# A change to a kernel

A Trainium2 kernel in raw Bass. Each change is traced through the code before it is run; then its result is given, and at the end why.

## The inputs

From the reference program:

~~~python
D_MODEL = 1024
BATCH = 1
SEQ = 256
DEPTH = 2
GRID_W = 64
CTX_LEN = 256
N_MOD = 9
SC_WIDTH = 512
SC_KSIZE = 3
ML_HEADS = 4
ML_DQK = 128
ML_DV = 256
ML_CHUNK = 64
ML_QK_W = ML_HEADS * ML_DQK
ML_V_W = ML_HEADS * ML_DV
DA_HEADS = 4
DA_HALF = 64
DA_DV = 2 * DA_HALF
DA_QK_W = DA_HEADS * 2 * DA_HALF
DA_V_W = DA_HEADS * DA_DV
Q_BLOCK = 128
ROPE_BASE = 10000.0
FFN_HIDDEN = 2816
ALPHA = (2 * DEPTH) ** 0.25
BETA = (8 * DEPTH) ** -0.25
LN_EPS = 1e-5
kernel_name = 'hybrid_conv_mlstm_diffattn_prefix_block'
_drawn_inputs = setup_inputs
def setup_inputs(seed: int = 0) -> dict:
    key = jax.random.key(seed)
    ks = iter(jax.random.split(key, 32))
    def nrm(shape, s):
        return jax.random.normal(next(ks), shape, jnp.float32) * s
    n_in = sum(mixer_split_sizes())
    f_off = 3 * SC_WIDTH + 2 * ML_QK_W + 2 * ML_V_W + 2 * ML_HEADS
    forget_bias = jnp.tile(jnp.linspace(3.0, 6.0, ML_HEADS, dtype=jnp.float32), 2)
    return {
        'x': nrm((BATCH, SEQ, D_MODEL), 1.0),
        'c': nrm((BATCH, D_MODEL), 1.0),
        'ctx': nrm((BATCH, CTX_LEN, D_MODEL), 1.0),
        'c_ctx': nrm((D_MODEL,), 1.0),
        'w_ada': nrm((DEPTH, D_MODEL, N_MOD * D_MODEL), 0.5 * D_MODEL ** -0.5),
        'b_ada': nrm((DEPTH, N_MOD * D_MODEL), 0.02),
        'ln_g': 1.0 + nrm((DEPTH, 3, D_MODEL), 0.02),
        'ln_b': nrm((DEPTH, 3, D_MODEL), 0.02),
        'ffn1_up': nrm((DEPTH, D_MODEL, 2 * FFN_HIDDEN), D_MODEL ** -0.5),
        'ffn1_down': nrm((DEPTH, FFN_HIDDEN, D_MODEL), BETA * FFN_HIDDEN ** -0.5),
        'ffn2_up': nrm((DEPTH, D_MODEL, 2 * FFN_HIDDEN), D_MODEL ** -0.5),
        'ffn2_down': nrm((DEPTH, FFN_HIDDEN, D_MODEL), BETA * FFN_HIDDEN ** -0.5),
        'w_in': nrm((DEPTH, D_MODEL, n_in), D_MODEL ** -0.5),
        'b_in': nrm((DEPTH, n_in), 0.02).at[:, f_off:f_off + 2 * ML_HEADS].add(forget_bias),
        'conv_w': nrm((DEPTH, SC_KSIZE, SC_WIDTH), SC_KSIZE ** -0.5),
        'w_sc': nrm((DEPTH, SC_WIDTH, D_MODEL), BETA * SC_WIDTH ** -0.5),
        'w_ml': nrm((DEPTH, ML_V_W, D_MODEL), BETA * ML_V_W ** -0.5),
        'w_da': nrm((DEPTH, DA_V_W, D_MODEL), BETA * DA_V_W ** -0.5),
        'w_o': nrm((DEPTH, D_MODEL, D_MODEL), BETA * D_MODEL ** -0.5),
        'lam_q1': nrm((DEPTH, DA_HALF), 0.1),
        'lam_k1': nrm((DEPTH, DA_HALF), 0.1),
        'lam_q2': nrm((DEPTH, DA_HALF), 0.1),
        'lam_k2': nrm((DEPTH, DA_HALF), 0.1),
        'da_norm_g': 1.0 + nrm((DEPTH, DA_DV), 0.02),
    }
def setup_inputs(seed=0):
    import zlib
    import numpy as np
    out = dict(_drawn_inputs(seed))
    spreads = {}
    factors = {'lam_q1': 3.371, 'lam_k1': 8.0, 'lam_q2': 8.0, 'lam_k2': 8.0, 'da_norm_g': 45.346}
    for name, (base, spread) in spreads.items():
        noise = np.random.default_rng([zlib.crc32(name.encode()), seed]).standard_normal(out[name].shape)
        drawn = base * np.exp(spread * noise) if base else spread * noise
        out[name] = jnp.asarray(drawn.astype(out[name].dtype))
    for name, factor in factors.items():
        out[name] = (out[name] * factor).astype(out[name].dtype)
    return out
~~~

## The kernel

This version passes the check below. Parts that the changes do not touch are left out, as marked.

~~~python
import math
import numpy as np
import concourse.bass as bass
from concourse import mybir
F32 = mybir.dt.float32
F32R = mybir.dt.float32r
ACT = mybir.ActivationFunctionType
ALU = mybir.AluOpType
AXX = mybir.AxisListType.X
P = 128
D = 1024
KD = D // P
SEG = 256
TOK = 2 * SEG
TT = TOK // P
DEPTH = 2
# ... lines 17 to 19 left out
MG_COL = 4608
# ... lines 21 to 23 left out
DA_HALF = 64
ALPHA = (2 * DEPTH) ** 0.25
# ... lines 26 to 45 left out
assert ADA_OF[1, "up0"] + ADA_UP == ADA_OF[1, "down0"] == DEPTH * ADA_BLOCKS - ADA_DOWN[1]
NORMS = 3 * DEPTH
# ... lines 48 to 70 left out
def before(n, count, first=1):
# ... lines 72 to 118 left out
def evacuation_order(order, layer, vector):
# ... lines 120 to 123 left out
    for h in range(HEADS):
        if layer == DEPTH - 1:
# ... lines 126 to 131 left out
ORDERS = [proj_order(layer) for layer in range(DEPTH)]
# ... lines 133 to 147 left out
def attention_units(layer):
    tiles = range(2 if layer == DEPTH - 1 else 0, TT)
    return [(head, t, range(2 if t < 2 else 4)) for t in tiles for head in range(HEADS)], 16 * layer
# ... lines 151 to 172 left out
GATE_ORDERS = [gate_order(layer) for layer in range(DEPTH)]
GATE_KN = {"gs": KD, "gm": KD, "gd": KD, "sc": 4, "ml": 8, "da": 4}
GATE_CHUNKS = [[step for step in order if step[0] in GATE_KN] for order in GATE_ORDERS]
assert [len(a) for a in GATE_CHUNKS] == [6 * KD] * DEPTH
# ... lines 177 to 188 left out
def bases():
    out, r, a, d = {}, 0, 4, 4
    for layer in range(DEPTH):
# ... lines 192 to 203 left out
LATE = BASES[DEPTH - 1, "gate"][0]
assert LATE % RAW == 0
FIRST_SLOT = {2: RAW_LATE, 3: RAW_LATE + 1}
def raw_place(base, c, i=0, step=0):
# ... lines 208 to 215 left out
    before = LATE // RAW - 1 if slot < RAW else 0
# ... lines 217 to 230 left out
def build(nc, x, c, ctx, c_ctx, w_ada, b_ada, ln_g, ln_b, ffn1_up, ffn1_down, ffn2_up, ffn2_down,
          w_in, b_in, conv_w, w_sc, w_ml, w_da, w_o, lam_q1, lam_k1, lam_q2, lam_k2, da_norm_g,
          consts, out):
# ... lines 234 to 247 left out
    con = at("con", [P, 1154], F32)
    ident, mask_f, mask_b = con[:, 0:128], con[:, 128:256], con[:, 256:384]
    rot_w, mean_w = con[:, 384:512], con[:, 512:640]
    rope_cos, rope_sin = con[:, 640:896], con[:, 896:1152]
    cols = at("cols", [P, 4, P], F32)
    mods = at("mods", [P, DEPTH * MODT, 2], F32)
# ... lines 254 to 264 left out
    neg_lam = at("neg_lam", [P, DEPTH], F32)
    lam_e = at("lam_e", [P, DEPTH, 2], F32)
    gate_bias = at("gate_bias", [P, DEPTH], F32)
    small = at("small", [P, 16], F32)
# ... lines 269 to 275 left out
    KB = 1024
# ... lines 277 to 281 left out
    x_in = at("x_in", [P, TT, D], F32, region)
    rows = at("rows", [P, 4, P], F32, region + 16 * KB)
# ... lines 284 to 286 left out
    lam_in = at("lam_in", [P, DEPTH, 4, DA_HALF], F32, region + 20 * KB)
    lam_p = at("lam_p", [P, DEPTH, 2, DA_HALF], F32, region + 22 * KB)
# ... lines 289 to 364 left out
    def down_kn(c, apart=False):
        return len((LAST_K if apart else DOWN_K)[c % 4])
    def split_room(r):
        if is_apart(r):
            return last_chunks(APART[r][0]) + 4 - 4 * KD
        if is_apart(r - SPLIT):
            return r - 2 * SPLIT + 1
        return r - SPLIT + 1
    ps = [nc.alloc_psum_tensor(f"ps{i}", [P, 512], F32) for i in range(8)]
    mean_of, spread_of = (ps[6], ps[4]), (ps[7], ps[5])
    LAST_DOWN = (4, 5)
    def sem(name):
# ... lines 377 to 383 stand in the diff
        sem(n) for n in ("cs_split", "stage_hi_done", "stage_lo_done", "stage_used"))
    zeroed = sem("zeroed")
    rows_turned, cols_ready, cs_ready, lam_dot, lam_exp = (
        sem(n) for n in ("rows_turned", "cols_ready", "cs_ready", "lam_dot", "lam_exp"))
    x_turned, hi_done, lo_done, chunk_used, evac_act, evac_dve = (
        sem(n) for n in ("x_turned", "hi_done", "lo_done", "chunk_used", "evac_act", "evac_dve"))
    ada_copied, ada_done, ada_ev, g_hi_done, g_ready, sum_done = (
        sem(n) for n in ("ada_copied", "ada_done", "ada_ev", "g_hi_done", "g_ready", "sum_done"))
    ada_in = [sem(f"ada_in{i}") for i in range(2)]
    ada_mul, ada_turned, ada_totalled = (sem(n) for n in ("ada_mul", "ada_turned", "ada_totalled"))
    ln_pivot, ln_pivot_out, ln_cent, ln_sq, ln_added, ln_rest = (
        sem(n) for n in ("ln_pivot", "ln_pivot_out", "ln_cent", "ln_sq", "ln_added", "ln_rest"))
    ln_cols, ln_mean, ln_var, ln_std, ln_inverse, ln_spread, ln_xn, half_done = (
        sem(n) for n in ("ln_cols", "ln_mean", "ln_var", "ln_std", "ln_inverse", "ln_spread", "ln_xn", "half_done"))
    cols_mod, u_hi_done, u_ready, h_ready = (sem(n) for n in ("cols_mod", "u_hi_done", "u_ready", "h_ready"))
    yf_ready, y_hi_done, y_ready = (sem(n) for n in ("yf_ready", "y_hi_done", "y_ready"))
    v_turned, v_placed, rot_done, rope_done = (sem(n) for n in ("v_turned", "v_placed", "rot_done", "rope_done"))
    wg_ready, mg_done, gate_act, gate_dve, gate_turn = (
        sem(n) for n in ("wg_ready", "mg_done", "gate_act", "gate_dve", "gate_turn"))
    ng_ready, s_ready, e_ready, pw_ready = (sem(n) for n in ("ng_ready", "s_ready", "e_ready", "pw_ready"))
    num_ready, hsum_ready, h_turned, ht_ready = (sem(n) for n in ("num_ready", "hsum_ready", "h_turned", "ht_ready"))
    sc_ready, smax_ready, p_ready, wgt_ready, wgt_turned, wt_ready, o_ready, o_copied, o_sq = (
        sem(n) for n in ("sc_ready", "smax_ready", "p_ready", "wgt_ready", "wgt_turned", "wt_ready",
                         "o_ready", "o_copied", "o_sq"))
    o_std, o_scaled, o_turned, yda_f, yda_h, yda_ready = (
        sem(n) for n in ("o_std", "o_scaled", "o_turned", "yda_f", "yda_h", "yda_ready"))
    ada_summed = sem("ada_summed")
    z_part, z_sum, z_hi_done, z_ready = (sem(n) for n in ("z_part", "z_sum", "z_hi_done", "z_ready"))
    gate_abs = sem("gate_abs")
    out_turned, out_ready, out_done = (sem(n) for n in ("out_turned", "out_ready", "out_done"))
    wg_cleared = sem("wg_cleared")
    dve_chain = sem("dve_chain")
    act_chain = sem("act_chain")
# ... lines 417 to 422 left out
    def t0_of(layer, x_only=True):
        return SEG if layer == DEPTH - 1 and x_only else 0
# ... lines 425 to 427 left out
        layer, i = (n - 1) // 3, (n - 1) % 3
# ... lines 429 to 437 left out
        layer, i = (n - 1) // 3, (n - 1) % 3
# ... lines 439 to 461 left out
    def proj_done(layer, n):
# ... lines 463 to 465 left out
        return (evac_act, a0 + a + 1) if EVAC_ENGINE[kind] == "act" else (evac_dve, d0 + d + 1)
# ... lines 467 to 469 left out
    def gate_free(layer, n):
# ... lines 471 to 474 left out
        return (evac_act, a0 + gate_nth(step) + 1) if step[0] in SIGMOIDS else (evac_dve, d0 + gate_nth(step) + 1)
    SIGMOIDS = ("gs", "gm", "gd")
    def as_rows(a):
        return a.rearrange("(r p) -> r p", p=P)
    VECTOR_ROWS = [(as_rows(c_ctx), 3, 60, 8), (c.rearrange("a (r p) -> (a r) p", p=P), 3, 68, 8)]
    for layer in range(DEPTH):
        VECTOR_ROWS += [(as_rows(b_ada[layer]), layer, 0, 72), (as_rows(b_in[layer, 0:MG_COL]), 2, 72 * layer, 36),
                        (as_rows(b_in[layer, MG_COL + 16:N_IN]), *((2, 36) if layer == 0 else (3, 0)), 36)]
    VECTOR_ROWS += [(ln_g.rearrange("l i (r p) -> (l i r) p", p=P), 0, 72, 48),
                    (ln_b.rearrange("l i (r p) -> (l i r) p", p=P), 1, 72, 48),
                    (conv_w.rearrange("l t (r p) -> (l t r) p", p=P), 3, 36, 24), (da_norm_g, 3, 76, 2)]
    block = nc.Block()
# ... lines 487 to 499 stand in the diff
                sp.dma_start(stage[:, 4 * b + j, :].rearrange("p (k n) -> p k n", k=2),
                             ada_v[0, :, 2 * j:2 * j + 2, b * BLOCK:(b + 1) * BLOCK]).then_inc(stage_in[b][j], 16)
        def load(place, src, kt_n):
            slot, _, split_before = place
            wait(sp, lo_done, split_before)
            sp.dma_start(raw_tiles(slot, kt_n), src).then_inc(raw_in[slot], 16)
        def ada_load(stage2, block, j, layer, first_column):
            wait(sp, ada_mul, 16 * (block - 4) + 4 * j - 4)
            sp.dma_start(stage2[:, j % 2, :].rearrange("p (k n) -> p k n", k=2),
                         ada_v[layer, :, 2 * j:2 * j + 2, bass.ds(first_column, BLOCK)]).then_inc(ada_in[j % 2], 16)
        def columns(a, first, column):
            return a[:, :, first:][:, :, bass.ds(column, P)]
        def up(layer, f):
# ... lines 513 to 516 left out
            def body(i):
                has = block is not None and (not isinstance(i, int) or begin <= i < begin + ADA_UP)
                if has:
                    ada_layer = (block - begin + (i if isinstance(i, int) else PEELED)) // ADA_BLOCKS
                    nth = i - begin + (block - ADA_BLOCKS * ada_layer)
                    ada_column = BLOCK * (nth if isinstance(i, int) else sp.snap(nth))
                    early = isinstance(i, int) and begin == i == 1
                for q in range(4):
                    load(raw_place(base, q, i, 4), columns(src, q // 2 * P + q % 2 * FH, 2 * i * P), KD)
                    if has and early:
                        if q == RAW - 1:
                            sp.wait_ge(lo_done, 4)
                            for j in range(4):
                                ada_load(ada_in_up, block, j, ada_layer, ada_column)
                    elif has:
                        if isinstance(i, int) and q == 0:
                            sp.wait_ge(chunk_used, base + 1)
                        ada_load(ada_in_up, block - begin + i, q, ada_layer, ada_column)
            body(0)
            if base == 0:
                sp.dma_start(con[:, P:1152], consts[:, P:1152]).then_inc(const_rest, 16)
            if f == 0:
                wait(sp, chunk_used, BASES[layer, "up0"][0])
                sp.dma_start(wg_in[:, :, :], w_in[layer, :, MG_COL:MG_COL + 16].rearrange("(k p) n -> p k n", p=P)
# ... lines 541 to 543 left out
            with sp.Fori(PEELED, UP_BODIES - 1) as i:
                body(i)
            body(UP_BODIES - 1)
        def down(layer, f):
# ... lines 548 to 550 left out
            def body(i):
                ada = block is not None and isinstance(i, int) and i < ADA_DOWN[layer]
                for q in range(8):
                    ks = (LAST_K if is_apart(base + 8 * i + q) else DOWN_K)[q % 4]
                    load(raw_place(base, q, i, 8), columns(src[:, ks[0]:ks[-1] + 1, :], q // 4 * P, 2 * i * P), len(ks))
                    if ada and q >= 4:
                        if q == 4:
                            sp.wait_ge(g_ready, KF * (2 * layer + f + 1))
# ... lines 559 to 561 left out
        def mixer(layer):
# ... lines 563 to 570 left out
            if base == LATE:
                sp.wait_ge(lo_done, LATE)
                sp.wait_ge(h_ready, KD * 5)
            for n, (kind, k) in enumerate(GATE_CHUNKS[layer]):
# ... lines 575 to 586 left out
            run(sp, KD // 4, body_o)
        for layer in range(DEPTH):
            up(layer, 0)
            down(layer, 0)
            mixer(layer)
            up(layer, 1)
            down(layer, 1)
        for q in range(2):
            for s in range(2):
                sp.wait_ge(out_ready, 2 * q + s + 1)
                sp.dma_start(out[0, s * P:(s + 1) * P, q * 512:(q + 1) * 512], y_out[:, s, q * 512:(q + 1) * 512]
                             ).then_inc(out_done, 16)
# ... lines 599 to 608 stand in the diff
                if d >= 4:
                    pe.wait_ge(evac_act if d % 2 == 0 else evac_dve, (d - 4) // 2 + 1)
                for t in range(TT):
                    m = pe.transpose(ps[d % 4][:, t * P:(t + 1) * P], x_in[:, t, d * P:(d + 1) * P], ident)
                m.then_inc(x_turned, 1)
        def ada_turn(block, bank, rows_n, pick):
            pe.wait_ge(ada_copied, block + 1)
            for t in range(4):
                m = pe.matmul(ps[bank][:, 2 * t:2 * t + 2], ada_row[0:rows_n, t * P:(t + 1) * P], pick,
# ... lines 618 to 626 stand in the diff
                pe.wait_ge(stage_lo_done, n + 1)
                for e in range(2):
                    own = slice(e * BLOCK, (e + 1) * BLOCK)
                    pe.matmul(ps[4 + b][0:4, :], cs4[:, 2 * j + e, :], stage_hi[:, n % 4, own], start=(j + e == 0), stop=False)
                    m = pe.matmul(ps[4 + b][0:4, :], cs4[:, 2 * j + e, :], stage_lo[:, n % 4, own], start=False,
                                  stop=False)
                m.then_inc(stage_used, 1)
            if b == 3:
                ada_turn(2, 6, 4, pick)
            pe.wait_ge(stage_in[b][3], 16)
            for e in range(2):
                m = pe.matmul(ps[4 + b][0:4, :], cs_wide[:, 6 + e, :], stage[:, 4 * b + 3, e * BLOCK:(e + 1) * BLOCK],
# ... lines 639 to 643 left out
        def ada_columns(block):
# ... lines 645 to 649 left out
            for s in range(2):
                for t in range(4):
                    m = pe.transpose(ps[4 + s][:, t * P:(t + 1) * P], ada_acc[s][:, t * P:(t + 1) * P], ident)
            m.then_inc(ada_turned, 1)
        def chunk(r, slot, bank, parts, cols_of, first=True, last=True, ready=None, signal=chunk_used,
                  after_k=None, then=None):
            pe.wait_ge(lo_done, r + 1)
            for n, (a_hi, a_lo) in enumerate(parts):
# ... lines 658 to 676 left out
        def statistics(n, order):
# ... lines 678 to 680 left out
            for t, tok in enumerate(halves_of(seg)):
                pe.matmul(spread_of[order][:, t:t + 1], scr[5][:, tok], one, start=True, stop=True)
            pe.wait_ge(ln_added, added_before(n) + branch_index(n, KD - 1, order))
            for t, tok in enumerate(halves_of(seg)):
# ... lines 685 to 687 left out
        def spread(n, order):
            _, seg = seg_order(n)[order]
            pe.wait_ge(ln_inverse, segs_before(n) + order + 1)
            for t, tok in enumerate(halves_of(seg)):
                m = pe.matmul(spread_of[order][:, tok], stat[:, order, 6 + t:7 + t].to_broadcast([P, P]), ident,
                              start=True, stop=True)
            m.then_inc(ln_spread, 1)
        def interleaved(base, n):
            orders = seg_order(n)[0:1] if n == 4 else seg_order(n)
            items = [(order, seg, k) for order, (_, seg) in enumerate(orders) for k in range(KD)]
            for step in range(len(items) + LAG[3]):
                for q in range(4):
# ... lines 700 to 703 left out
                    if nth == 0:
                        pe.wait_ge(lo_done, base + q + 1)
                        if n and is_wo(n):
                            pe.wait_ge(evac_dve, branch_done(n, 4 + q, len(orders) - 1))
# ... lines 708 to 720 left out
        def up(layer, f, n):
# ... lines 722 to 725 left out
            if n == 0:
                pe.wait_ge(evac_act, a0)
                pe.wait_ge(evac_dve, d0)
            interleaved(base, n)
            def body(i):
                for q in range(4):
                    pe.wait_ge(evac_act if q % 2 == 0 else evac_dve, (a0 if q % 2 == 0 else d0) - 1 + 2 * i + q // 2)
# ... lines 733 to 735 left out
            if n == 0:
                pe.wait_ge(const_rest, 16)
# ... lines 738 to 742 left out
        def down(layer, f):
# ... lines 744 to 746 left out
            pe.wait_ge(evac_act, a0 - 1)
            pe.wait_ge(evac_dve, d0 - 1)
# ... lines 749 to 754 left out
            def body(i):
                for q in range(8):
                    if isinstance(i, int) and i == 0 and q < 4:
                        pe.wait_ge(g_ready, KF * (2 * layer + f) + DOWN_K[q][-1] + 1)
                    if q % 4 == 0:
                        pe.wait_ge(evac_dve, d0 - 1 + 2 * i + q // 4)
# ... lines 761 to 768 left out
            pe.wait_ge(evac_dve, d0 - 1 + 2 * i)
            if len(segs) == 2:
                for q in range(8):
                    if q == 4:
                        pe.wait_ge(evac_dve, d0 - 1 + 2 * i + 1)
# ... lines 774 to 782 left out
            else:
# ... lines 784 to 787 left out
                pe.wait_ge(evac_dve, d0 - 1 + 2 * i + 1)
# ... lines 789 to 806 left out
        def turn_v(layer, v):
            kind, i = ("mv", v) if v < 8 else ("dv", v - 8)
            pe.wait_ge(evac_act, BASES[layer, "proj"][1] + PLANS[layer][kind, i][2] + 1)
# ... lines 810 to 815 left out
            for t in range(TT):
                m = pe.transpose(ps[value_bank(v)][:, t * P:(t + 1) * P], scr[4 + v % 2][:, t * P:(t + 1) * P], ident)
            m.then_inc(v_turned, 1)
        def rope(layer, i):
            kind = ("dq", i) if i < 4 else ("dk", i - 4)
            pe.wait_ge(evac_act, BASES[layer, "proj"][1] + PLANS[layer][kind][2] + 1)
# ... lines 822 to 825 left out
        def gates(layer):
            pe.wait_ge(wg_ready, layer + 1)
            for k in range(KD):
                pe.wait_ge(u_ready, u_count(3 * layer + 1, 1, k))
                for n, (w, a) in enumerate(((wg_hi, u_hi), (wg_hi, u_lo), (wg_lo, u_hi))):
# ... lines 831 to 833 left out
        def gates_turn(layer):
            pe.wait_ge(gate_dve, layer + 1)
            pe.wait_ge(v_placed, 12 * layer + 8)
            for t in range(TT):
                m = pe.transpose(ps[7][:, t * P:(t + 1) * P], gt[0][:, t * P:(t + 1) * P], ident)
            m.then_inc(gate_turn, 1)
        def ml_scores(layer, head, s):
            t0 = t0_of(layer)
            u = HEADS * layer + head
            if s == 0:
# ... lines 844 to 846 left out
                for n in range(2):
                    own, row = slice(64 * n, 64 * n + 64), 64 * n + head
                    m = pe.matmul(ps[4 + n][:, t0:TOK], ident[own, row:row + 1].to_broadcast([64, P]),
# ... lines 850 to 852 left out
                pe.wait_ge(evac_act, a0 + PLANS[layer]["mq", head][2] + 1)
                pe.wait_ge(evac_dve, d0 + PLANS[layer]["mk", head][3] + 1)
# ... lines 855 to 858 left out
        def turn_h(layer, head, t):
# ... lines 860 to 863 left out
            for e in range(2):
                m = pe.transpose(ps[4 + e][:, t * P:(t + 1) * P], hs[:, t % 2, e * P:(e + 1) * P], ident)
            m.then_inc(h_turned, 1)
        def ml_numerator(layer, head, t):
# ... lines 868 to 874 left out
            for n, w in enumerate("fb"):
# ... lines 876 to 892 left out
        def turn_weights(layer, v):
# ... lines 894 to 898 left out
            for k in units[v][2]:
                m = pe.transpose(ps[TURN_BANK][:, k * P:(k + 1) * P], wgt[:, k * P:(k + 1) * P], ident)
# ... lines 901 to 910 left out
        def attention_outputs(layer):
# ... lines 912 to 914 left out
            for head in range(HEADS):
                pe.wait_ge(o_scaled, HEADS * layer + head + 1)
                for t in range(t0_of(layer) // P, TT):
                    m = pe.transpose(ps[TURN_O_BANK[head]][:, t * P:(t + 1) * P], oda[:, t, head, :], ident)
# ... lines 919 to 933 left out
        def mixer(layer):
# ... lines 935 to 963 left out
            if len(segs) == 2:
                for e in range(4):
                    pe.wait_ge(evac_dve, d0 + 1 + e)
                    part(e, 1, segs[0][1], half_done)
                for e in range(4):
                    pe.wait_ge(evac_dve, branch_done(n, 4 + e, 0))
# ... lines 970 to 975 left out
            else:
                for e in range(4):
                    pe.wait_ge(evac_dve, d0 + 1 + e)
# ... lines 979 to 981 left out
        for layer in range(DEPTH):
# ... lines 983 to 987 left out
        for q in range(2):
            pe.wait_ge(h_ready, KD * 6 + 4 * (q + 1))
            for s in range(2):
                n = 2 * q + s
                for k in range(4):
                    m = pe.transpose(ps[n][:, k * P:(k + 1) * P], h[:, 4 * q + k, SEG + s * P:SEG + (s + 1) * P], ident)
                m.then_inc(out_turned, 1)
    @block.scalar
    def _(act):
        chain = [0]
        def link(ins):
# ... lines 999 to 1004 stand in the diff
            act.wait_ge(raw_in[raw_slot], landed)
            hi, _, whole = split_views(r, slot, raw_slot, kn)
            act.activation(hi, whole, ACT.Copy).then_inc(hi_done, 1)
        def ahead(base, c, i=0, step=0, kn=KD):
            r = base + c + SPLIT
            if isinstance(i, int) and r + step * i >= CHUNKS:
                return
# ... lines 1012 to 1017 stand in the diff
        def stage_high(b):
            for j in range(3):
                n = 3 * b + j
# ... lines 1021 to 1042 stand in the diff
            s, seg = seg_order(n)[order]
            for k in ks:
                if k == 0 and order == 0:
                    act.wait_ge(cols_mod, n + 1)
                item, done = ITEM_OF[k], u_count(n, order, 0) - 1
                if n:
                    act.wait_ge(ln_xn, xn_count(n, order, k))
                if item >= 3:
                    act.wait_ge(u_ready, done + item - 1)
                elif order:
                    act.wait_ge(u_ready, done - 1 if item < 2 else done)
                act.activation(u32_of(n, k), h[:, k, seg], ACT.Identity, scale=mod_a[:, k, s:s + 1],
# ... lines 1055 to 1064 left out
        def squares(n, ks, order=0):
            for k in ks:
# ... lines 1067 to 1069 left out
                else:
                    act.wait_ge(evac_dve, branch_done(n, k, order))
# ... lines 1072 to 1074 left out
                else:
                    t, dst = seg_order(n)[order][1], scr[1]
                    earlier = own - 1
                if k and earlier > 0:
                    act.wait_ge(ln_added, added_before(n) + earlier)
                act.activation(dst[:, t], h[:, k, t], ACT.Square).then_inc(ln_sq, 1)
        def pivot_out(n):
            t = slice(norm_t0(n), TOK)
            act.wait_ge(ln_pivot, n)
            act.activation(scr[3][:, t], ps[6][:, t], ACT.Copy, scale=KD / pivot_tiles(n)).then_inc(ln_pivot_out, 1)
        def deviation(n, order):
            act.wait_ge(ln_var, segs_before(n) + order + 1)
# ... lines 1087 to 1094 stand in the diff
            block = ADA_OF.get((layer, f"up{f}"))
            begin = ADA_BEGIN.get((layer, f"up{f}"))
            n = 3 * layer + 2 * f
            def body(i):
                for q in range(4):
                    ahead(base, q, i, 4)
                    act.wait_ge(chunk_used, base + q + 1 + 4 * i)
                    if q % 2 == 0:
                        act.wait_ge(evac_dve, d0 - 1 + 2 * i + q // 2)
                        act.activation(scr[q // 2][:, t0:TOK], ps[q][:, t0:TOK], ACT.Silu).then_inc(evac_act, 1)
                    else:
                        act.wait_ge(evac_dve, d0 + 1 + 2 * i + q // 2)
                        act.activation(g_hi[:, 2 * i + q // 2, t0:TOK], scr[2 + q // 2][:, t0:TOK], ACT.Copy
                                       ).then_inc(g_hi_done, 1)
                    if q == 2 and block is not None and (not isinstance(i, int) or begin <= i < begin + ADA_UP):
                        ada_totals(block - begin + i)
# ... lines 1111 to 1116 stand in the diff
            body(UP_BODIES - 1)
        def ada_totals(block):
            act.wait_ge(ada_turned, block - 3)
            wait(act, ada_ev, block)
            for s in range(2):
                for t in range(4):
                    own = ps[4 + s][:, t * P:(t + 1) * P]
                    m = act.activation(own, own, ACT.Copy, accum_out=ada_total[:, t, s:s + 1])
            m.then_inc(ada_totalled, 1)
        def down(layer, f):
            base = BASES[layer, f"down{f}"][0]
            block = ADA_OF.get((layer, f"down{f}"))
# ... lines 1129 to 1149 left out
            if two:
# ... lines 1151 to 1168 left out
                if f:
                    silu_table()
# ... lines 1171 to 1175 left out
        def split_y(y, src, hi, k, t0):
            act.wait_ge(yf_ready, y + 1)
            act.activation(hi[:, k, t0:TOK], src[:, t0:TOK], ACT.Copy).then_inc(y_hi_done, 1)
        def proj(layer, step):
# ... lines 1180 to 1193 left out
            if kind == "cg":
# ... lines 1195 to 1197 left out
                if i:
                    act.wait_ge(evac_dve, d0 + PLANS[layer]["sx", i - 1][3] + 1)
# ... lines 1200 to 1213 left out
            act.activation(dst, ps[PROJ_BANK[n]][:, t0:TOK], func, bias=bias, scale=0.5 if kind == "mo" else 1.0
                           ).then_inc(evac_act, 1)
        def gates(layer, part):
            if part == 0:
                act.wait_ge(mg_done, layer + 1)
                act.wait_ge(gate_in, 16 * 4 * DEPTH)
                act.activation(gt[1][:, :], ps[6][:, :], ACT.Identity, bias=gate_bias[:, layer:layer + 1]
                               ).then_inc(gate_act, 1)
            elif part == 1:
                act.wait_ge(gate_abs, layer + 1)
                link(act.activation(gt[3][64:128, :], gt[3][64:128, :], ACT.Exp, scale=-1.0))
                act.activation(gt[3][64:128, :], gt[3][64:128, :], ACT.Ln, bias=1.0).then_inc(gate_act, 1)
        def ml_gates(layer):
            act.wait_ge(gate_turn, layer + 1)
            turned = ps[7][:, :].rearrange("p (t n) -> p t n", t=TT)
            act.activation(am[:, :, :], turned, ACT.Copy).then_inc(gate_act, 1)
            act.activation(nam[:, :, :], turned[:, :, 0:64], ACT.Copy, scale=-1.0).then_inc(gate_act, 1)
            act.activation(em[:, :, :], turned[:, :, 64:128], ACT.Exp, scale=-1.0).then_inc(gate_act, 1)
        def ml_scores(layer, head, s):
# ... lines 1233 to 1238 left out
            for n in range(2):
# ... lines 1240 to 1243 left out
                for b, e in found:
                    cuts = [(b, e)]
                    if diag is not None and b <= diag * P < e:
# ... lines 1247 to 1249 left out
                        m = act.activation(xt[:, n, own], xt[:, n, own], ACT.Exp, scale=-1.0)
                        cuts = [(b, diag * P), ((diag + 1) * P, e)]
                    for cb, ce in cuts:
                        if cb < ce:
                            m = act.activation(xt[:, n, cb:ce], ps[4 + n][:, cb:ce], ACT.Exp,
                                               bias=am[:, s, row:row + 1])
                m.then_inc(e_ready, 1)
        def ml_turned(layer, head):
            t0 = t0_of(layer)
            act.wait_ge(h_turned, nth_out(layer, head, TT - 1) + 1)
            for e in range(2):
                m = act.activation(ht[:, 2 * head + e, t0:TOK], ps[4 + e][:, t0:TOK], ACT.Copy, scale=0.5)
            m.then_inc(ht_ready, 1)
        def probabilities(layer, v):
# ... lines 1264 to 1266 left out
            for j in range(2):
                act.wait_ge(smax_ready, 2 * (u0 + v) + j + 1)
                act.activation(prob[j][:, 0:nk], ps[SCORE_BANK + j][:, 0:nk], ACT.Exp,
                               scale=DA_HALF ** -0.5, bias=att[:, v % 2, j:j + 1],
                               accum_out=att[:, v % 2, 2 + j:3 + j]).then_inc(p_ready, 1)
        def weights(layer, v):
# ... lines 1273 to 1278 left out
            act.activation(wgt_t[:, 0:nk], ps[TURN_BANK][:, 0:nk], ACT.Copy).then_inc(wt_ready, 1)
# ... lines 1280 to 1286 left out
        def head_deviations(layer):
# ... lines 1288 to 1290 left out
            act.activation(ssq[:, first:TT, :], ssq[:, first:TT, :], ACT.Sqrt, scale=1.0 / P, bias=small[:, 0:1]
                           ).then_inc(o_std, 1)
        def attention_high(layer):
# ... lines 1294 to 1296 left out
            for head in range(HEADS):
                act.wait_ge(yda_f, 4 * layer + head + 1)
                act.activation(yda_hi[:, head, t0:TOK], yda_whole[:, head, t0:TOK], ACT.Copy).then_inc(yda_h, 1)
        def gated_chunk(layer, step):
# ... lines 1301 to 1304 left out
            if kind in SIGMOIDS:
                act.wait_ge(chunk_used, base + n + 1)
                if kind == "gs":
                    wait(act, evac_dve, d0 + k - 1 if k >= 2 else 0)
                    if k < 2:
                        act.wait_ge(rope_done, 8 * (layer + 1))
                elif kind == "gm":
                    act.wait_ge(*((evac_dve, d0 + KD + k - 1) if k < 2 else (z_part, KD * layer + k - 1)))
# ... lines 1313 to 1322 left out
                act.activation(gate_temp(step)[:, t0:TOK], ps[n % 4][:, t0:TOK], ACT.Tanh, scale=0.5,
                               bias=cols[:, ct, cc:cc + 1]).then_inc(evac_act, 1)
            elif kind == "da":
                act.wait_ge(z_sum, KD * layer + k + 1)
                act.activation(z_hi[:, k, t0:TOK], gate_temp(step)[:, t0:TOK], ACT.Copy).then_inc(z_hi_done, 1)
        def mixer(layer):
            t0 = t0_of(layer)
            for step in evacuation_order(ORDERS[layer], layer, vector=False):
                if step[0] == "mq" and layer == DEPTH - 1:
# ... lines 1332 to 1386 left out
                squares(n, (6, 7), 0)
                deviation(n, 0)
                ahead(base, 2, 1, 4)
                modulate(n, 0, (0, 1))
                ahead(base, 3, 1, 4)
                modulate(n, 0, range(2, KD))
            silu_table()
        act.wait_ge(evac_act, 4)
        act.wait_ge(evac_dve, 4)
        modulate(0, 0, (0, 1))
        split(2, 2, raw_place(2, 0))
        modulate(0, 0, (2, 3))
# ... lines 1399 to 1407 stand in the diff
            mixer(layer)
            up(layer, 1)
            down(layer, 1)
        for q in range(2):
            for s in range(2):
                act.wait_ge(out_turned, 2 * q + s + 1)
                act.activation(y_out[:, s, q * 512:(q + 1) * 512], ps[2 * q + s][:, :], ACT.Copy
                               ).then_inc(out_ready, 1)
    @block.gpsimd
    def _(pool):
        for layer in range(DEPTH):
            pool.wait_ge(chunk_used, BASES[layer, "down0"][0] + 4 * KD)
# ... lines 1420 to 1422 left out
    def _(dve):
# ... lines 1424 to 1433 left out
            dve.wait_ge(dve_chain, value)
        def split(r, slot, place, kn=KD):
            dve.wait_ge(hi_done, r + 1)
            wait(dve, chunk_used, split_room(r))
            hi, lo, whole = split_views(r, slot, place[0], kn)
            dve.tensor_tensor(lo, whole, hi.bitcast(F32), ALU.subtract).then_inc(lo_done, 1)
        def ahead(base, c, i=0, step=0, kn=KD):
            r = base + c + SPLIT
            if isinstance(i, int) and r + step * i >= CHUNKS:
                return
            split(r + step * i, r % SPLIT, raw_place(base, c + SPLIT, i, step), kn)
        dve.memset(gate_bias[:, :], 0.0).then_inc(zeroed, 1)
# ... lines 1446 to 1451 stand in the diff
        def ada_copy(block):
            dve.wait_ge(ada_summed, block + 1)
            wait(dve, ada_done, block)
            dve.tensor_copy(ada_row[:, :], ps[4 + block][0:4, :]).then_inc(ada_copied, 1)
        def ada_place(block, layer, total):
            first = 4 * block - layer * MODT
            m0 = 4 * block
            if isinstance(block, int):
                bias, dst = cols[:, layer, first:first + 4], mods[:, m0:m0 + 4, :]
            else:
                bias, dst = cols[:, layer, bass.ds(first, 4)], mods[:, bass.ds(m0, 4), :]
            dve.tensor_tensor(dst, total, bias.unsqueeze(2).to_broadcast([P, 4, 2]), ALU.add).then_inc(ada_ev, 1)
        def ada_add(block, layer):
            dve.wait_ge(ada_totalled, block - 3)
            ada_place(block, layer, ada_total[:, :, :])
# ... lines 1467 to 1476 stand in the diff
            dve.tensor_tensor(stage_lo[:, n % 4, :], stage[:, 4 * b + j, :], stage_hi[:, n % 4, :].bitcast(F32),
                              ALU.subtract).then_inc(stage_lo_done, 1)
        dve.wait_ge(cs_ready, 1)
        link(dve.tensor_copy(cs4[:, :, 0:2], cs[:, :, :]))
# ... lines 1481 to 1495 stand in the diff
        split(0, 0, raw_place(0, 0))
        ada_first(2)
        ada_first(3)
        dve.wait_ge(evac_act, 4)
        dve.wait_ge(evac_dve, 4)
        dve.wait_ge(ada_ev, 4)
        link(dve.tensor_scalar(mod_a[:, :, :], mods[:, KD:2 * KD, :], 1.0, None, ALU.add))
        dve.engine_nop().then_inc(cols_mod, 1)
        def lambda_products():
            dve.wait_ge(lam_landed, 64)
            for layer in range(DEPTH):
                link(dve.tensor_tensor(lam_p[:, layer], lam_in[:, layer, 0:4:2, :], lam_in[:, layer, 1:4:2, :], ALU.mult))
            dve.tensor_reduce(lam_e[:, :, :], lam_p[:, :, :, :], AXX, ALU.add).then_inc(lam_dot, 1)
        def halved_biases():
            dve.wait_ge(cols_ready, 4)
            for layer in range(DEPTH):
# ... lines 1512 to 1515 left out
        def lambdas():
            dve.wait_ge(lam_exp, 1)
            for layer in range(DEPTH):
                lam_init = 0.8 - 0.6 * math.exp(-0.3 * layer)
                link(dve.tensor_tensor(neg_lam[:, layer:layer + 1], lam_e[:, layer, 1:2], lam_e[:, layer, 0:1], ALU.subtract))
# ... lines 1521 to 1562 left out
        def add_rest(n, k, order):
            _, seg = seg_order(n)[order]
            dve.wait_ge(evac_dve, branch_done(n, k, order))
# ... lines 1566 to 1571 left out
        def late_branch(n, k, bank, order):
# ... lines 1573 to 1577 left out
            m.then_inc(evac_dve, 1)
# ... lines 1579 to 1587 left out
        def take_mean(n, order, k0, k1):
            _, seg = seg_order(n)[order]
            dve.wait_ge(ln_mean, segs_before(n) + order + 1)
            dve.wait_ge(evac_dve, branch_done(n, KD - 1, order))
# ... lines 1592 to 1631 left out
        def add_branch(tile, bank, t0, evac, total):
# ... lines 1633 to 1635 left out
            m.then_inc(evac_dve, 1)
            dve.wait_ge(evac_dve, evac)
# ... lines 1638 to 1646 left out
        def up(layer, f):
# ... lines 1648 to 1652 left out
            def body(i):
# ... lines 1654 to 1657 left out
                for q in range(4):
# ... lines 1659 to 1662 left out
                    if q % 2:
                        dve.wait_ge(chunk_used, base + q + 1 + 4 * i)
                        dve.wait_ge(evac_act, a0 + e + 1 + 2 * i)
                        dve.tensor_tensor(scr[2 + e][:, t0:TOK], scr[e][:, t0:TOK], ps[q][:, t0:TOK], ALU.mult
                                          ).then_inc(evac_dve, 1)
                    if q < 3 and mac:
                        ada_products(ada_in_up, block - begin + 1 + i, q)
                    if q % 2:
                        dve.wait_ge(g_hi_done, g0 + e + 1 + 2 * i)
                        dve.tensor_tensor(g_lo[:, 2 * i + e, t0:TOK], scr[2 + e][:, t0:TOK],
                                          g_hi[:, 2 * i + e, t0:TOK].bitcast(F32), ALU.subtract
                                          ).then_inc(g_ready, 1)
                if add:
# ... lines 1676 to 1681 stand in the diff
                body(i)
            with dve.Fori(PEELED, UP_BODIES - 2) as i:
                body(i)
            body(UP_BODIES - 2)
            body(UP_BODIES - 1)
        def ada_products(stage2, block, j, es=range(2)):
            n = 16 * (block - 4) + 4 * j
            dve.wait_ge(ada_in[j % 2], 32 * (block - 4) + 16 * (j // 2) + 16)
            if j == 0:
                wait(dve, ada_turned, block - 4)
            for e in es:
                for s in range(2):
# ... lines 1694 to 1793 left out
        def proj(layer, step):
# ... lines 1795 to 1803 left out
            if kind == "mk":
                dve.wait_ge(chunk_used, base + r + 1)
                dve.tensor_scalar(kt[:, i, :], bank[:, :], bias, DQK ** -0.5, ALU.add, ALU.mult).then_inc(evac_dve, 1)
            elif kind == "sx":
                dve.wait_ge(chunk_used, base + r + 1)
                dve.wait_ge(evac_act, a0 + PLANS[layer]["cg", i][2] + 1)
# ... lines 1810 to 1814 left out
                m.then_inc(evac_dve, 1)
                dve.wait_ge(evac_dve, d0 + d + 1)
# ... lines 1817 to 1822 left out
            elif kind == "sb":
                dve.wait_ge(chunk_used, base + r + 1)
                dve.scalar_tensor_tensor(scr[2 + y % 2][:, t0:TOK], bank[:, t0:TOK], bias, cv[:, t0:TOK],
                                         ALU.add, ALU.mult).then_inc(evac_dve, 1)
                dve.wait_ge(evac_dve, d0 + d + 1)
                dve.engine_nop().then_inc(yf_ready, 1)
                split_y(y, scr[2 + y % 2], ysc_hi, ysc_lo, i, t0)
            elif kind == "mo":
                dve.wait_ge(evac_act, a0 + a + 1)
# ... lines 1832 to 1904 left out
        def ml_numerator(layer, head, t):
# ... lines 1906 to 1912 left out
            for n in range(2):
                m = dve.tensor_scalar(small[:, 12 + n:13 + n], num[n][:, 256:257], -1.0, None, ALU.mult)
            link(m)
            for n in range(2):
                row = 32 * n + head
                m = dve.scalar_tensor_tensor(small[:, 6 + n:7 + n], small[:, 12 + n:13 + n],
                                             em[:, t, row:row + 1], num[n][:, 256:257], ALU.max, ALU.max)
            link(m)
            link(dve.reciprocal(small[:, 8:10], small[:, 6:8]))
            if nt >= 2:
                dve.wait_ge(h_turned, nt - 1)
            link(dve.tensor_scalar(hf[:, :], num[0][:, 0:256], small[:, 8:9], None, ALU.mult))
            dve.scalar_tensor_tensor(hs[:, t % 2, :], num[1][:, 0:256], small[:, 9:10], hf[:, :],
# ... lines 1926 to 1981 left out
        def gated_chunk(layer, step):
# ... lines 1983 to 1991 left out
            dve.wait_ge(evac_act, a0 + gate_nth(step) + 1)
            done = d0 + gate_nth(step) + 1
            dve.scalar_tensor_tensor(so_far if kind == "sc" else sig, sig, 1.0, ps[n % 4][:, t], ALU.add, ALU.mult
                                     ).then_inc(evac_dve, 1)
# ... lines 1996 to 1998 left out
            dve.wait_ge(evac_dve, done)
# ... lines 2000 to 2008 left out
        def mixer(layer):
            t0 = t0_of(layer)
            for step in evacuation_order(ORDERS[layer], layer, vector=True):
                if step[0] == "mq" and layer == DEPTH - 1:
# ... lines 2013 to 2141 left out
                scaled(n, 0, 4)
                low_half(n, 0, 3)
                low_half(n, 0, 4)
        low_half(0, 0, 0)
        split(1, 1, raw_place(1, 0))
        low_half(0, 0, 1)
        split(2, 2, raw_place(2, 0))
        low_half(0, 0, 2)
        split(3, 3, raw_place(3, 0))
        for item in range(3, len(ITEM)):
            low_half(0, 0, item)
        for item in range(len(ITEM)):
# ... lines 2154 to 2160 stand in the diff
            up(layer, 0)
            down(layer, 0)
            mixer(layer)
            up(layer, 1)
            down(layer, 1)
    block.__exit__(None, None, None)
def constants():
    out = np.zeros((P, 1154), np.float32)
    row, col = np.arange(P)[:, None], np.arange(P)[None, :]
    out[:, 0:128] = row == col
    out[:, 128:256] = col >= row
    out[:, 256:384] = col <= row
# ... lines 2173 to 2184 left out
_INS = ["x", "c", "ctx", "c_ctx", "w_ada", "b_ada", "ln_g", "ln_b", "ffn1_up", "ffn1_down", "ffn2_up",
        "ffn2_down", "w_in", "b_in", "conv_w", "w_sc", "w_ml", "w_da", "w_o", "lam_q1", "lam_k1", "lam_q2",
        "lam_k2", "da_norm_g"]
def kernel(**inputs):
# ... lines 2189 to 2192 left out
    for name in _INS + ["consts"]:
        a = constants() if name == "consts" else np.ascontiguousarray(inputs[name])
# ... lines 2195 to 2200 left out
~~~

## The check

Each version is built for the chip and then run in the instruction-level simulator with its race detector on. The run must end, and the outputs must be finite and agree with the reference within bounds. A version can fail by a data race, a semaphore race, a deadlock, NaN or inf, wrong values, a read of memory that it has not written, or a refusal by the build. The simulator fills memory that was never written with NaN and refuses most reads of bytes that still belong to an earlier tile.

## Change 1, to the kernel above

~~~diff
--- before.py
+++ after.py
@@ -377,7 +377,7 @@
         return nc.alloc_semaphore(name)
     const_in, x_landed, rows_in, lam_landed, gate_in, wg_landed = (
         sem(n) for n in ("const_in", "x_landed", "rows_in", "lam_landed", "gate_in", "wg_landed"))
-    const_rest = sem("const_rest")
+    ident_in, const_rest = sem("ident_in"), sem("const_rest")
     raw_in = [sem(f"raw_in{i}") for i in range(RAW_LATE + len(FIRST_SLOT))]
     stage_in = [[sem(f"stage_in{b}_{j}") for j in range(4)] for b in range(4)]
     cs_split, stage_hi_done, stage_lo_done, stage_used = (
@@ -487,13 +487,13 @@
     block.__enter__()
     @block.sync
     def _(sp):
-        sp.dma_start(con[:, 0:P], consts[:, 0:P]).then_inc(const_in, 16)
+        sp.dma_start(con[:, 0:P], consts[:, 0:P]).then_inc(ident_in, 16)
+        for p_, a in enumerate((ctx, x)):
+            sp.dma_start(x_in[:, 2 * p_:2 * p_ + 2, :], a[0].rearrange("(t p) d -> p t d", p=P)
+                         ).then_inc(x_landed, 16)
         sp.dma_start(con[0:4, 1152:1154], consts[0:4, 1152:1154]).then_inc(const_in, 16)
         for a, tile, r0, n in VECTOR_ROWS[1::2]:
             sp.dma_start(rows[r0:r0 + n, tile, :], a).then_inc(rows_in, 16)
-        for p_, a in enumerate((ctx, x)):
-            sp.dma_start(x_in[:, 2 * p_:2 * p_ + 2, :], a[0].rearrange("(t p) d -> p t d", p=P)
-                         ).then_inc(x_landed, 16)
         ada_v = w_ada.rearrange("l (k p) n -> l p k n", p=P)
         for b in range(4):
             for j in range(4):
@@ -599,10 +599,11 @@
         sp.wait_ge(out_done, 64)
     @block.tensor
     def _(pe):
-        pe.wait_ge(const_in, 32)
-        pe.wait_ge(rows_in, 16 * 12)
-        for n, r in enumerate((120, 120, 108, 78)):
-            pe.transpose(ps[4 + n][:, 0:r], rows[0:r, n, :], ident[0:r, 0:r]).then_inc(rows_turned, 1)
+        pe.wait_ge(ident_in, 16)
+        def turn_rows():
+            pe.wait_ge(rows_in, 16 * 12)
+            for n, r in enumerate((120, 120, 108, 78)):
+                pe.transpose(ps[4 + n][:, 0:r], rows[0:r, n, :], ident[0:r, 0:r]).then_inc(rows_turned, 1)
         def turn_x(tiles):
             pe.wait_ge(x_landed, 32)
             for d in tiles:
@@ -618,9 +619,12 @@
                               start=True, stop=True)
             m.then_inc(ada_done, 1)
         pick = con[0:4, 1152:1154]
+        turn_x(range(4))
+        turn_rows()
+        turn_x(range(4, KD))
         pe.wait_ge(cs_split, 1)
         pe.wait_ge(cols_ready, 4)
-        turn_x(range(KD))
+        pe.wait_ge(const_in, 16)
         for b in range(4):
             for j in range(3):
                 n = 3 * b + j
@@ -999,6 +1003,8 @@
             chain[0] += 1
             ins.then_inc(act_chain, 1)
             act.wait_ge(act_chain, chain[0])
+        def silu_table():
+            act.activation(small[:, 15:16], small[:, 0:1], ACT.Silu)
         def split(r, slot, place, kn=KD):
             wait(act, chunk_used, split_room(r))
             raw_slot, landed, _ = place
@@ -1012,6 +1018,13 @@
             split(r + step * i, r % SPLIT, raw_place(base, c + SPLIT, i, step), kn)
         for a, tile, r0, n in VECTOR_ROWS[0::2]:
             act.dma_start(rows[r0:r0 + n, tile, :], a).then_inc(rows_in, 16)
+        def place_x(tiles):
+            for d in tiles:
+                act.wait_ge(x_turned, d + 1)
+                act.activation(h[:, d, :], ps[d % 4][:, :], ACT.Copy).then_inc(evac_act, 1)
+        act.wait_ge(zeroed, 2)
+        silu_table()
+        place_x((0, 2))
         act.wait_ge(cols_ready, 4)
         act.activation(cs[:, :, 0], cols[:, 3, 60:68], ACT.Silu)
         act.activation(cs[:, :, 1], cols[:, 3, 68:76], ACT.Silu).then_inc(cs_ready, 1)
@@ -1021,22 +1034,9 @@
                 act.wait_ge(stage_in[b][j], 16)
                 wait(act, stage_used, n - 3)
                 act.activation(stage_hi[:, n % 4, :], stage[:, 4 * b + j, :], ACT.Copy).then_inc(stage_hi_done, 1)
-        for d in range(0, KD, 2):
-            act.wait_ge(x_turned, d + 1)
-            act.activation(h[:, d, :], ps[d % 4][:, :], ACT.Copy).then_inc(evac_act, 1)
-        stage_high(0)
-        for n, a in enumerate((lam_q1, lam_k1, lam_q2, lam_k2)):
-            act.dma_start(lam_in[:, :, n, :], a.rearrange("l d -> (l d)").partition_broadcast(P)
-                          .rearrange("p (l d) -> p l d", l=DEPTH)).then_inc(lam_landed, 16)
-        stage_high(1)
-        act.wait_ge(zeroed, 2)
-        for layer in range(DEPTH):
-            for q in range(4):
-                act.dma_start(gate_bias[32 * q:32 * q + 4, layer:layer + 1],
-                              b_in[layer, MG_COL + 4 * q:MG_COL + 4 * q + 4].rearrange("(p a) -> p a", a=1)
-                              ).then_inc(gate_in, 16)
-        stage_high(2)
-        stage_high(3)
+        place_x((4, 6))
+        for b in range(4):
+            stage_high(b)
         for r in range(2):
             split(r, r, raw_place(r, 0))
         def modulate(n, order, ks):
@@ -1087,8 +1087,6 @@
             act.activation(stat[:, order, 4:6], stat[:, order, 2:4], ACT.Sqrt, bias=small[:, 0:1]).then_inc(ln_std, 1)
         def sqrt_table():
             act.activation(small[:, 15:16], small[:, 0:1], ACT.Sqrt)
-        def silu_table():
-            act.activation(small[:, 15:16], small[:, 0:1], ACT.Silu)
         def up(layer, f):
             base, a0, d0 = BASES[layer, f"up{f}"]
             t0 = t0_of(layer) if f else 0
@@ -1111,6 +1109,10 @@
                     if isinstance(i, int) and i == 0:
                         residual(n, (2 * q, 2 * q + 1))
             body(0)
+            if base == 0:
+                act.wait_ge(lam_dot, 1)
+                act.activation(lam_e[:, :, :], lam_e[:, :, :], ACT.Exp).then_inc(lam_exp, 1)
+                silu_table()
             body(1)
             with act.Fori(2, UP_BODIES - 1) as i:
                 body(i)
@@ -1399,9 +1401,15 @@
         split(3, 3, raw_place(3, 0))
         modulate(0, 0, (4, 5, 6, 7))
         modulate(0, 1, range(KD))
-        act.wait_ge(lam_dot, 1)
-        act.activation(lam_e[:, :, :], lam_e[:, :, :], ACT.Exp).then_inc(lam_exp, 1)
-        silu_table()
+        for n, a in enumerate((lam_q1, lam_k1, lam_q2, lam_k2)):
+            act.dma_start(lam_in[:, :, n, :], a.rearrange("l d -> (l d)").partition_broadcast(P)
+                          .rearrange("p (l d) -> p l d", l=DEPTH)).then_inc(lam_landed, 16)
+        act.wait_ge(zeroed, 2)
+        for layer in range(DEPTH):
+            for q in range(4):
+                act.dma_start(gate_bias[32 * q:32 * q + 4, layer:layer + 1],
+                              b_in[layer, MG_COL + 4 * q:MG_COL + 4 * q + 4].rearrange("(p a) -> p a", a=1)
+                              ).then_inc(gate_in, 16)
         for layer in range(DEPTH):
             up(layer, 0)
             down(layer, 0)
@@ -1446,6 +1454,11 @@
         dve.memset(cs_wide[:, :, 2:4], 0.0)
         link(dve.memset(small[:, 0:1], EPS))
         dve.memset(small[:, 1:2], 0.0).then_inc(zeroed, 1)
+        def place_x(tiles):
+            for d in tiles:
+                dve.wait_ge(x_turned, d + 1)
+                dve.tensor_copy(h[:, d, :], ps[d % 4][:, :]).then_inc(evac_dve, 1)
+        place_x((1, 3))
         for n, r in enumerate((120, 120, 108, 78)):
             dve.wait_ge(rows_turned, n + 1)
             dve.tensor_copy(cols[:, n, 0:r], ps[4 + n][:, 0:r]).then_inc(cols_ready, 1)
@@ -1467,10 +1480,6 @@
         def ada_first(block):
             dve.wait_ge(ada_done, block + 1)
             ada_place(block, 0, ps[4 + block][:, 0:8].rearrange("p (t s) -> p t s", s=2))
-        def place_x(tiles):
-            for d in tiles:
-                dve.wait_ge(x_turned, d + 1)
-                dve.tensor_copy(h[:, d, :], ps[d % 4][:, :]).then_inc(evac_dve, 1)
         def stage_low(b, j):
             n = 3 * b + j
             dve.wait_ge(stage_hi_done, n + 1)
@@ -1481,15 +1490,15 @@
         dve.tensor_tensor(cs4[:, :, 2:4], cs[:, :, :], cs4[:, :, 0:2].bitcast(F32), ALU.subtract).then_inc(cs_split, 1)
         dve.memset(res_g[:, :], ALPHA)
         dve.memset(res_b[:, :], 0.0)
-        place_x((1, 3, 5, 7))
+        place_x((5, 7))
         for b in range(4):
             stage_low(b, 0)
-            if b >= 2:
-                ada_first(b - 2)
             stage_low(b, 1)
             stage_low(b, 2)
             if b:
                 ada_copy(b - 1)
+        ada_first(0)
+        ada_first(1)
         dve.wait_ge(ada_ev, 2)
         dve.tensor_copy(mod_b[:, :, :], mods[:, 0:KD, :])
         ada_copy(3)
@@ -1676,6 +1685,7 @@
                     ada_add(block - begin + i, (block - begin + (i if isinstance(i, int) else PEELED)) // ADA_BLOCKS)
             body(0)
             if base == 0:
+                lambda_products()
                 halved_biases()
                 lambdas()
             for i in range(1, PEELED):
@@ -2154,7 +2164,6 @@
             low_half(0, 1, item)
             if item < 4:
                 ada_products(ada_in_up, ADA_OF[0, "up0"], item // 2, [item % 2])
-        lambda_products()
         for j in (2, 3):
             ada_products(ada_in_up, ADA_OF[0, "up0"], j)
         for layer in range(DEPTH):
~~~

### Trace

1. Hunks in order.
- Semaphore `ident_in` is added beside `const_rest`.
- SP: the `con[:, 0:P]` DMA signals `ident_in`; the two `x_in` DMAs move ahead of the pick DMA and the SP row DMAs.
- PE: the row transposes become `turn_rows()`. The new order is `turn_x(range(4))`, `turn_rows()`, `turn_x(range(4, KD))`, then the `cs_split`, `cols_ready` and `const_in` waits. Banks 0-3 and 4-7.
- ACT: `silu_table` is defined earlier; a `zeroed` wait, a dummy Silu and `place_x((0, 2))` precede the `cs` work, and `place_x((4, 6))` follows it. The `lam_in` and `gate_bias` DMAs leave the stage phase.
- ACT `up`: Exp on `lam_e` and a Silu load come after `body(0)` when `base == 0`.
- ACT tail: the lambda and gate-bias DMAs are issued just before the layer loop.
- DVE: `place_x((1, 3))` precedes the `cols` copies, `place_x((5, 7))` follows; `ada_first(0)` and `(1)` move after the stage loop; `lambda_products()` moves into `up` after `body(0)`.

2. Constants. Does PE read `ident` or `pick` before it lands? `ident` is `con[:, 0:128]`, exactly the bytes of the DMA that raises `ident_in` by 16, and PE's first instruction is `pe.wait_ge(ident_in, 16)`. `pick` is `con[0:4, 1152:1154]`, now the only printed increment of `const_in`; `pe.wait_ge(const_in, 16)` stands before the stage loop and before every `ada_turn`. Each semaphore has one DMA and waits for its full 16, which the Trainium skill's DMA page requires. No other wait on `const_in` is printed.

3. Rows. `VECTOR_ROWS` has 2 + 3*2 + 4 = 12 entries, 6 through SP (`[1::2]`) and 6 through ACT (`[0::2]`). `turn_rows` waits for 192 = 12*16, the complete total, so no subset can satisfy it. ACT issues its six before its new `zeroed` wait, so none of the rows PE needs is held back by that wait.

4. PE banks in the new order. d = 0..3 write `ps[0..3]` with no wait beyond `x_landed` 32 (two DMAs, full). `turn_rows` writes `ps[4..7]`. d=4 needs `evac_act` 1, d=5 `evac_dve` 1, d=6 `evac_act` 2, d=7 `evac_dve` 2. ACT's `place_x((0, 2))` supplies 1 and 2 after reading banks 0 and 2; DVE's `place_x((1, 3))` supplies 1 and 2 after reading banks 1 and 3. So d=4 overwrites bank 0 only after the d=0 copy, and d=7 bank 3 only after the d=3 copy. The later pair of calls brings each counter to 4, matching `wait_ge(evac_act, 4)` and `wait_ge(evac_dve, 4)`.

5. Could PE collide with a reader in banks 4-7? DVE copies `ps[4 + n]` into `cols` after `rows_turned` n+1, while PE is in banks 0-3. The stage matmul into `ps[4 + b]` follows `pe.wait_ge(cols_ready, 4)`. Closed.

6. Startup cycle? ACT: `zeroed` 2 comes from DVE's opening memsets, which wait for nothing but a link. ACT then waits `x_turned` 1 and 3, which PE gives without ACT. DVE waits `x_turned` 2 and 4, then `rows_turned`. PE in d=4..7 needs only the first copies. ACT waits `cols_ready` 4, gives `cs_ready`, and then waits `x_turned` 5 and 7. DVE takes `cs_ready`, gives `cs_split`, then `x_turned` 6 and 8. PE needs `cs_split` last. Every edge points backward.

7. `silu_table` reads `small[:, 0:1]` and writes `small[:, 15:16]`. The EPS memset is linked before the increment that makes `zeroed` 2, so column 0 is written. Both increments are needed for 2. Column 15 is a scratch cell in the printed lines. `place_x` on DVE and `silu_table` on ACT are each defined ahead of their first call.

8. `ada_first(0)` and `(1)`. They read `ps[4][:, 0:8]` and `ps[5][:, 0:8]`, after `ada_done` 1 and 2. Might those banks be overwritten in the longer interval? For b = 2, 3 the printed stage matmuls use `ps[6]` and `ps[7]`, and `ada_turn(2, 6, ...)` uses bank 6. The calls for blocks 0 and 1 are in unprinted lines. Blocks' later uses of banks 4 and 5 lie behind chunk work needing `u_ready`, which needs `cols_mod`, issued after `ada_ev` 4. Progress: `ada_copy(2)` at b=3 waits `ada_done` 2, which depends on `ada_copied` 2 from b=2, not on `ada_ev`. After the loop, `ada_first(0)`, `(1)` raise `ada_ev` to 2, and `dve.wait_ge(ada_ev, 2)` precedes the `mod_b` copy.

9. Lambda chain. ACT issues four `lam_in` DMAs before `up(0, 0)`; DVE finishes `body(0)`, waits `lam_landed` 64 = 4*16, links both products, and reduces with `lam_dot`. ACT finishes `body(0)`, waits `lam_dot`, does Exp with `lam_exp`; DVE then runs `lambdas`, waiting `lam_exp`. Does ACT's stop starve DVE's `body(0)`? ACT has already issued the `body(0)` Silu and `g_hi` writes, so DVE's waits there are met. PE may stall until ACT resumes, but neither engine's lambda work needs PE. `base == 0` selects only layer 0's `up0`, since the counter begins at r = 0. The Silu table is reloaded after Exp.

10. Bytes of `lam_in`: `region + 20 KB` to 22 KB, `lam_p` 22 to 23 KB. `x_in` takes 4*1024*4 = 16 KB and `rows` 2 KB from 16 KB, so neither overlaps. Is the longer life unsafe? Anything modulation, the first splits or the first half of `ada_products` write was already written before the old `lambda_products` read, so those buffers cannot share these bytes in the passing code. New neighbours are `body(0)` writes: `scr[0..3]` and `g_hi`/`g_lo` chunks 0 and 1, 2 KB each. Should g begin at `region`, chunks 0-1 end at 4 KB, and chunk 10 at 20 KB is written in body 5, after ACT's `lam_dot` wait and DVE's own reads in queue. The actual addresses of `scr` and g are left out; no printed line shows an overlap.

11. `gate_bias`. Its DMAs still follow `zeroed` 2, so the DVE memset comes first. The reader in `gates` waits `gate_in` 16*4*DEPTH = 128, and 2*4 DMAs give 128. The mixer follows `up` and `down`, so later issue is covered.

12. Weighing. No certain failure appears. The riskiest access is the prolonged use of `lam_in`, whose placement rests partly on unprinted addresses; its visible ordering is closed by `dve.wait_ge(lam_landed, 64)` and `act.wait_ge(lam_dot, 1)` before `body(1)`. The bank reuse is closed by the `(d - 4) // 2 + 1` waits. The forecast is a pass, with an unseen alias in `region` as the residual risk.

Verdict before the run: it passes the check (chance of passing: 84 in 100).

### Result

The version passed the check. It also gave the right result on a Trainium2 chip.

## Why change 1 passed

A near version failed with a data race:

~~~text
RaceCondition: Single-core race (core 0)
READ(small_70) without proper synchronization with prior op WRITE(small_70) which is DVE instruction #3, but this READ is only synchronized with DVE instructions through #0.
Prior Instruction I-16797 : DVE Memset out=[dt.float32@small_70_set:[[16, 128], [1, 1]]] mode=Const constant=925353388  update:S[dve_chain]++1
Current Instruction I-13405 : ACT Activation out=[dt.float32@small_70_set+15:[[16, 128], [1, 1]]] in=[dt.float32@small_70_set:[[16, 128], [1, 1]], 0, 1, 0] func=ActivationFunctionType.Silu 
~~~

From that version to this one:

~~~diff
--- before.py
+++ after.py
@@ -1023,4 +1023,5 @@
                 act.wait_ge(x_turned, d + 1)
                 act.activation(h[:, d, :], ps[d % 4][:, :], ACT.Copy).then_inc(evac_act, 1)
+        act.wait_ge(zeroed, 2)
         silu_table()
         place_x((0, 2))
~~~

The easiest place to break is the dummy Silu added near the front of ACT's queue. `silu_table()` reads `small[:, 0:1]`, which DVE writes with `link(dve.memset(small[:, 0:1], EPS))`. The engines run independently, as the Trainium skill's architecture page says, so a semaphore must order the read.

The line is `act.wait_ge(zeroed, 2)`. The increments printed are on the `gate_bias` memset and on `dve.memset(small[:, 1:2], 0.0)`. The second is issued only after the EPS memset's `link` wait, so a count of 2 means the EPS bytes are complete.

The near version lacks only that wait. Its message names the pair: the ACT Silu reading column 0 into column 15, and the DVE memset with constant 925353388, the bit pattern of 1e-5. Counting from `gate_bias`, that memset is DVE's third instruction, matching "#3"; "through #0" says ACT had waited for no DVE instruction. The message gives the deciding rule: a read must be synchronized with the prior write.

In the kernel before the change the first `silu_table()` call stood after ACT's `act.wait_ge(zeroed, 2)` ahead of the `gate_bias` DMAs, and after `act.wait_ge(cols_ready, 4)`. The call added near the front stands ahead of both of those waits, so it needs its own. No chip run of the near version is shown.

The trace in hindsight. The forecast was right. Step 7 decided it: it tied the EPS memset's link to the increment that makes `zeroed` 2. Step 12 ranked the `lam_in` placement as riskier than that read, though the near version failed at the read. Step 5 is loose: while DVE copies `ps[4]`, PE may still be turning rows into `ps[5]` to `ps[7]`, but those are other banks. Step 10 rested on left-out addresses and did not take up `ada_products` for j = 2 and 3, which now run before `lambda_products`; step 8 rested on left-out lines, among them the `ada_turn` calls for blocks 0 and 1. The pass settles both doubts for the simulator, and the chip's right result agrees for its run.

To carry over. When an instruction issued for a side effect, such as an activation-table load, is moved to the front of an engine's queue, check which wait covers its real operand read, and that the awaited count implies completion of that operand's write.
